# A change to a kernel

A Trainium2 kernel in Tile for eight cores. Each change is traced through the code before it is run; then its result is given, and at the end why.

## The inputs

From the reference program:

~~~python
D_MODEL = 2048
BATCH = 1
SEQ = 256
DEPTH = 2
CTX_LEN = 256
GRID_W = 64
CHUNK = 128
EPS = 1e-6
A_HEADS = 4
A_DIM = 128
A_WIDTH = A_HEADS * A_DIM
B_HEADS = 8
B_KV_HEADS = 2
HEAD_DIM = 128
B_GROUP = B_HEADS // B_KV_HEADS
B_WIDTH = B_HEADS * HEAD_DIM
B_KV_WIDTH = B_KV_HEADS * HEAD_DIM
WINDOW = 128
ROPE_THETA = 10000.0
ROPE_FREQS = HEAD_DIM // 4
C_GROUPS = 4
C_DIM = 128
C_WIDTH = C_GROUPS * C_DIM
MIX_WIDTH = A_WIDTH + B_WIDTH + C_WIDTH
SPLIT_SIZES = (A_WIDTH, A_WIDTH, A_WIDTH, B_WIDTH, B_KV_WIDTH, B_KV_WIDTH, B_WIDTH, C_WIDTH, C_WIDTH)
IN_COLS = 3 * A_WIDTH + 2 * B_WIDTH + 2 * B_KV_WIDTH + 2 * C_WIDTH
NEG_INF = -1e30
kernel_name = "hybrid_gmlp_swa_fnet_diffusion_trunk"
_drawn_inputs = setup_float32
def setup_float32(seed: int = 0) -> dict:
    key = jax.random.key(0)
    ks = jax.random.split(key, 20)
    nrm = jax.random.normal
    f32 = jnp.float32
    return {
        "x": nrm(ks[0], (BATCH, SEQ, D_MODEL), f32),
        "c": nrm(ks[1], (BATCH, D_MODEL), f32),
        "ctx": nrm(ks[2], (BATCH, CTX_LEN, D_MODEL), f32),
        "c_ctx": nrm(ks[3], (D_MODEL,), f32),
        "w_mod": nrm(ks[4], (DEPTH, D_MODEL, 3 * D_MODEL), f32) * D_MODEL ** -0.5,
        "b_mod": nrm(ks[5], (DEPTH, 3 * D_MODEL), f32) * 0.01,
        "g_pre": 1.0 + 0.01 * nrm(ks[6], (DEPTH, D_MODEL), f32),
        "g_post": 1.0 + 0.01 * nrm(ks[7], (DEPTH, D_MODEL), f32),
        "w_in": nrm(ks[8], (DEPTH, D_MODEL, IN_COLS), f32) * D_MODEL ** -0.5,
        "w_out": nrm(ks[9], (DEPTH, MIX_WIDTH, D_MODEL), f32) * MIX_WIDTH ** -0.5,
        "g_sgu": 1.0 + 0.01 * nrm(ks[10], (DEPTH, A_WIDTH), f32),
        "w_sgu": nrm(ks[11], (DEPTH, A_HEADS, CHUNK, CHUNK), f32) * CHUNK ** -0.5,
        "b_sgu": nrm(ks[12], (DEPTH, A_HEADS, CHUNK), f32) * 0.01,
        "sink": nrm(ks[13], (DEPTH, B_HEADS), f32) * 0.5,
        "w_fourier": nrm(ks[14], (DEPTH, C_GROUPS, C_DIM, C_DIM), f32) * C_DIM ** -0.5,
        "b_fourier": nrm(ks[15], (DEPTH, C_GROUPS, C_DIM), f32) * 0.01,
    }
def setup_float32(seed=0):
    import zlib
    import numpy as np
    out = dict(_drawn_inputs(seed))
    spreads = {}
    factors = {'b_mod': 3.051,
     'g_pre': 5.301,
     'g_post': 7.411,
     'g_sgu': 8.0,
     'b_sgu': 8.0,
     'sink': 8.0,
     'b_fourier': 8.0}
    for name, (base, spread) in spreads.items():
        noise = np.random.default_rng([zlib.crc32(name.encode()), seed]).standard_normal(out[name].shape)
        drawn = base * np.exp(spread * noise) if base else spread * noise
        out[name] = __import__('jax').numpy.asarray(drawn.astype(out[name].dtype))
    for name, factor in factors.items():
        out[name] = (out[name] * factor).astype(out[name].dtype)
    return out
def setup_inputs():
    return {k: jnp.asarray(v).astype(jnp.bfloat16) for k, v in setup_float32(0).items()}
~~~

## The kernel

This version passes the check below. Parts that the changes do not touch are left out, as marked.

~~~python
import math
import ml_dtypes
import numpy as np
import concourse.bass as bass
from concourse import mybir
from concourse.libnrt import PhysicalAddress, get_dma_mask_from_physical, logical_to_physical_core_id
BF = mybir.dt.bfloat16
F32 = mybir.dt.float32
FP = mybir.dt.float16
ACT = mybir.ActivationFunctionType
ALU = mybir.AluOpType
AX = mybir.AxisListType
GROUPS = [list(range(8))]
D = 2048
EPS = 1e-6
SCALE = 128 ** -0.5
def input_shard_spec():
    return {"w_out": (None, None, ("core_a", "core_b", "hbm"))}
def _const_blob():
    t = np.arange(256)
    d = np.arange(128)
    freqs = 10000.0 ** (-np.arange(32) / 32.0)
# ... lines 23 to 31 left out
    cc = 2 * np.pi * np.outer(d, d) / 128
# ... lines 33 to 59 left out
def kernel(tc, ins, outs):
# ... lines 61 to 67 left out
    with (
# ... lines 69 to 71 left out
        tc.psum_pool(name="pj", bufs=3) as pj,
        tc.psum_pool(name="tr", bufs=2) as tr,
        tc.psum_pool(name="sc", bufs=3) as scp,
    ):
        def tl(shape, dt, name, tag=None):
            return ap_.tile(shape, dt, name=name, tag=tag or name)
        TS = [slice(0, 256), slice(256, 512)]
        em = [tl([128, 8, 8], F32, f"em{l}") for l in range(2)]
        ev = [tl([128, 8, 2], F32, f"ev{i}") for i in range(3)]
        ey = [[tl([128, 8, 256], BF, f"ey{s}{j}") for j in range(2)] for s in range(2)]
        ess = [tl([128, 8, 2], F32, f"ess{s}") for s in range(2)]
        es2 = [tl([128, 8, 2], F32, f"es2{s}") for s in range(2)]
        hT = tl([128, 2, 8, 512], BF, "hT")
        es1 = [tl([128, 8, 1], F32, f"es1{t}") for t in range(2)]
        eo = [hT[:, 1, 4 * j:4 * j + 4, :].rearrange("p a (b c) -> p (a b) c", c=256) for j in range(2)]
        kraw = [tl([128, 512], FP, f"kraw{l}") for l in range(2)]
        vT = [tl([128, 512], FP, f"vT{l}") for l in range(2)]
        xT = [tl([128, 512], FP, f"xT{l}") for l in range(2)]
        shared = em + ev + ey[0] + ey[1] + ess + es2 + [hT] + es1 + kraw + vT + xT
        blob = tl([128, blob_np.shape[1]], BF, "blob")
        C = lambda n: blob[:, off[n][0]:off[n][1]]
        C16 = lambda n: blob16[:, off16[n][0]:off16[n][1]]
        blob16 = tl([128, blob16_np.shape[1]], FP, "blob16")
        cvec = tl([128, 16, 2], BF, "cvec")
        SYNC = mybir.DependencyInfo(mybir.DependencyClass.Sync, mybir.DependencyReason.DATA)
        window = []
        lim = [4.0]
        def ld(out, in_, cost):
            i = nc.sync.dma_start(out=out, in_=in_)
            while window and sum(c for _, c in window) > lim[0]:
                old = window.pop(0)[0]
                tc.add_manual_dep(i.ins, old.ins.name, SYNC, reason="pace")
            window.append((i, cost))
        xt_in = []
        def load_x(i):
            t = wp.tile([128, D], BF, name=f"xt{i}", tag=f"wi1{i + 1}")
            src = ins["x"] if i < 2 else ins["ctx"]
            ld(t[:], src[0, (i % 2) * 128:(i % 2) * 128 + 128, :], 1.6)
            xt_in.append(t[:])
        wm = {}
        def load_mod(l, j, tag):
            t = wp.tile([128, 16, 256], BF, name=f"wm{l}{j}", tag=tag)
            for q in range(2):
                ld(t[:, 8 * q:8 * q + 8],
                   ins["w_mod"][l, :, bass.ds(pid * 256 + j * D, 256)].rearrange("(p k) c -> p k c", k=16)[:, 8 * q:8 * q + 8], 1.6)
            wm[l, j] = t
        wi = {}
        def load_in(l, blks):
            w = ins["w_in"][l]
            segs = [
                (0, 0, 64, 2560 + (pid // 4) * 128 + (grp % 2) * 256 + par * 64),
                (0, 64, 128, pid * 64 + 4096),
                (1, 0, 64, pid * 64),
                (1, 64, 128, pid * 64 + 512),
                (2, 0, 128, pid * 128 + 1536),
                (3, 0, 128, pid * 128 + 3072),
                (4, 0, 64, pid * 64 + 1024),
                (4, 64, 128, pid * 64 + 4608),
            ]
            for b, lo, hi, o in sorted((q for q in segs if q[0] in blks), key=lambda q: blks.index(q[0])):
                if (l, b) not in wi:
                    wi[l, b] = wp.tile([128, 16, 128], BF, name=f"wi{l}{b}", tag="wi00" if (l, b) == (1, 3) else f"wi{l}{b}")
                n = 1 if hi - lo == 64 else 2
                for q in range(n):
                    ks = slice(q * 16 // n, (q + 1) * 16 // n)
                    ld(wi[l, b][:, ks, lo:hi], w[:, bass.ds(o, hi - lo)].rearrange("(k p) c -> p k c", p=128)[:, ks], 1.46)
        wo = {}
        def load_out(l):
            t = wp.tile([128, 2, 8, 256], BF, name=f"wo{l}")
            w = ins["w_out"][l]
            ld(t[0:64, 0], w[0:512, :].rearrange("(r p) c -> p r c", p=64), 0.8)
            ld(t[64:128, 0], w[1536:2048, :].rearrange("(r p) c -> p r c", p=64), 0.8)
            for q in range(2):
                ld(t[:, 1, 4 * q:4 * q + 4], w[512 + 512 * q:1024 + 512 * q, :].rearrange("(r p) c -> p r c", p=128), 0.8)
            wo[l] = t
        junk = wp.tile([128, D], BF, name="junk", tag="wi10")
        junk2 = wp.tile([128, D], BF, name="junk2", tag="wmC")
# ... lines 149 to 189 left out
        def powr(out, in_, e=nh):
            nc.gpsimd.tensor_tensor(out=out, in0=in_, in1=e, op=ALU.pow)
        ccm = tc.collective(replica_groups=GROUPS, shared_outs=[t[:] for t in shared], sems=30)
        with ccm as cc:
            sems = list(cc.sems)
            def bcast(dst, src, pat="R p f -> S p R f"):
                s = sems.pop(0)
                inc = cc.remote_dma_broadcast_einops(dst, src, remote_sem=s, repeat=pat)
                cc.wait_inc(s, inc, acquire=[dst])
            def arms():
                for arm in tc.SwitchCoreId([mybir.EngineType.Pool], n=512):
                    lg = int(arm.logical)
                    base = lg - lg % 8
                    def phys(r, arm=arm, base=base):
                        p = logical_to_physical_core_id(base + r, arm.node_id_4, trn_type="TRN2")
                        pa = PhysicalAddress.from_phys(p)
                        return pa.rid, pa.pnc, get_dma_mask_from_physical(arm.pa.phys, p)
                    yield lg % 8, phys
            def send_kvx(l, s, kvx):
                sem = sems.pop(0)
                for rank, phys in arms():
# ... lines 211 to 223 left out
                    for t in tr_:
                        cc.remote_dma_fused([t])
                cc.wait_inc(sem, 96, acquire=[kraw[l][:, TS[s]], vT[l][:, TS[s]], xT[l][:, TS[s]]])
            th = tl([128, 16, 2], F32, "th")
            nc.scalar.activation(th[:], cvec[:], ACT.Tanh, scale=0.5)
# ... lines 229 to 233 left out
            vc_p = tr.tile([128, 10], BF, name="vc_p", tag="tr")
# ... lines 235 to 244 left out
            def mod_part(l, js):
                for j in js:
                    ps = tr.tile([128, 2, 4], F32, name="modps", tag="tr")
                    for b in range(2):
                        for k in range(16):
                            nc.tensor.matmul(ps[:, b], lhsT=wm[l, j][:, k, b * 128:b * 128 + 128], rhs=sc[:, k, :],
                                             start=(k == 0), stop=False)
                        nc.tensor.matmul(ps[:, b], lhsT=bm[:, l, j, b * 128:b * 128 + 128], rhs=two[:], start=False, stop=True)
                    nc.vector.tensor_reduce(out=modv[l][:, j], in_=ps[:].rearrange("p b (h s) -> p b s h", h=2), axis=AX.X, op=ALU.add)
            def mod_send(l):
                nc.vector.tensor_copy(pm[l][:, :, 2:4], modv[l][:, 0])
                for b in range(2):
                    nc.vector.tensor_scalar(out=pm[l][:, b, 0:2], in0=modv[l][:, 1, b], scalar1=1.0, scalar2=gpre_f[:, l, b:b + 1],
                                            op0=ALU.add, op1=ALU.mult)
                bcast(em[l][:], pm[l][:].rearrange("p a b -> p (a b)"))
            def gates(l):
                mod_part(l, [2])
                for b in range(2):
                    nc.vector.tensor_scalar(out=gg[l][:, b], in0=modv[l][:, 2, b], scalar1=gpost_f[:, l, b:b + 1], scalar2=None, op0=ALU.mult)
            h0 = tl([128, 16, 512], FP, "h0")
            rsa = tl([128, 4], F32, "rsa")
            rs0 = tl([128, 4], F32, "rs0")
            dgx = tl([128, 4, 128], FP, "dgx")
            H = D // 2
            def xtile(i):
                nc.scalar.activation(junk[:, 0:H], xt_in[i][:, 0:H], ACT.Square, accum_out=rs0[:, i:i + 1])
                nc.vector.scalar_tensor_tensor(out=junk2[:, 0:H], in0=xt_in[i][:, H:D], scalar=1.0, in1=xt_in[i][:, H:D], op0=ALU.mult, op1=ALU.mult,
                                               accum_out=rsa[:, i:i + 1])
                nc.vector.tensor_tensor(out=rs0[:, i:i + 1], in0=rs0[:, i:i + 1], in1=rsa[:, i:i + 1], op=ALU.add)
                nc.vector.tensor_scalar(out=rs0[:, i:i + 1], in0=rs0[:, i:i + 1], scalar1=1.0 / D, scalar2=EPS, op0=ALU.mult, op1=ALU.add)
                powr(rs0[:, i:i + 1], rs0[:, i:i + 1], nh[:, 0:1])
                nc.vector.tensor_scalar(out=dgx[:, i], in0=C16("ident16"), scalar1=rs0[:, i:i + 1], scalar2=None, op0=ALU.mult)
            def xtrans(s):
                for g in range(8):
                    tp = tr.tile([128, 2, 256], F32, name="tp", tag="tr")
                    for kk in range(2):
                        k = g * 2 + kk
                        for t in range(2):
                            nc.tensor.matmul(tp[:, kk, t * 128:t * 128 + 128], lhsT=xt_in[2 * s + t][:, k * 128:k * 128 + 128], rhs=dgx[:, 2 * s + t],
                                             start=True, stop=True)
                    for kk in range(2):
                        k = g * 2 + kk
                        r, b = k // 2, k % 2
                        G = em[0][:, r, b * 4 + s:b * 4 + s + 1]
                        sh = em[0][:, r, b * 4 + 2 + s:b * 4 + 3 + s]
                        if kk % 2 == 0:
                            nc.vector.tensor_scalar(out=h0[:, k, TS[s]], in0=tp[:, kk], scalar1=G, scalar2=sh, op0=ALU.mult, op1=ALU.add)
                        else:
                            nc.scalar.activation(h0[:, k, TS[s]], tp[:, kk], ACT.Identity, bias=sh, scale=G)
            def x_own():
                for i in range(4):
                    nc.gpsimd.tensor_copy(xo[:, i], xt_in[i][:, bass.ds(pid * 256, 256)])
            xoT = tl([128, 2, 512], BF, "xoT")
            wsT = tl([128, 2, 128], BF, "wsT")
# ... lines 299 to 301 left out
            bfh = tl([128, 2], F32, "bfh")
            snf = tl([128, 2], F32, "snf")
            nsnf = tl([128, 2], F32, "nsnf")
            def consts():
                rp_ = tr.tile([128, 260], F32, name="rp_", tag="tr")
                nc.tensor.matmul(rp_[:, 0:258], lhsT=C("ones")[0:1, :], rhs=rw[:, 0:258], start=True, stop=True)
                nc.vector.tensor_scalar(out=gsh[:], in0=vcol[0:64, 8:10], scalar1=0.5, scalar2=None, op0=ALU.mult)
                nc.vector.tensor_scalar(out=bsh[:].rearrange("p l q -> p (l q)"), in0=rp_[0:64, 0:256], scalar1=0.5, scalar2=None, op0=ALU.mult)
                nc.vector.tensor_scalar(out=bfh[64:128], in0=vcol[64:128, 8:10], scalar1=0.5, scalar2=None, op0=ALU.mult)
                nc.vector.tensor_copy(snf[:], rp_[:, 256:258])
                nc.vector.tensor_scalar(out=nsnf[:], in0=rp_[:, 256:258], scalar1=-1.0, scalar2=None, op0=ALU.mult)
                for l in range(2):
                    tp = tr.tile([128, 128], BF, name="tp3", tag="tr")
                    nc.tensor.transpose(tp[:], wsg[:, l], C("ident"))
                    nc.vector.tensor_copy(wsT[:, l], tp[:])
                    fp = tr.tile([128, 128], F32, name="fp", tag="tr")
                    nc.tensor.matmul(fp[:, 0:64], lhsT=C("cc"), rhs=wfo[:, l], start=True, stop=True)
                    nc.tensor.matmul(fp[:, 64:128], lhsT=C("sc"), rhs=wfo[:, l], start=True, stop=True)
                    nc.scalar.mul(fw[:, l], fp[:], 0.5 / math.sqrt(256.0 * 128.0))
                for b in range(2):
                    tp = tr.tile([128, 4, 128], BF, name="tp2", tag="tr")
                    for i in range(4):
                        nc.tensor.transpose(tp[:, i], xo[:, i, b * 128:b * 128 + 128], C("ident"))
                    nc.vector.tensor_copy(xoT[:, b], tp[:].rearrange("p a b -> p (a b)"))
            r2b = [tl([128, 256], F32, f"r2b{s}") for s in range(2)]
            iv2 = [tl([1, 256], BF, f"iv2{s}") for s in range(2)]
            crow = tl([1, 6, 128], BF, "crow")
            def inproj(l, b, s):
                ps = pj.tile([128, 256], F32, name="ps", tag="pj")
                for k in range(16):
                    rhs = h0[:, k, TS[s]] if l == 0 else hT[:, s, k // 2, (k % 2) * 256:(k % 2) * 256 + 256]
                    nc.tensor.matmul(ps[:], lhsT=wi[l, b][:, k, :], rhs=rhs, start=(k == 0), stop=(k == 15 and l == 0))
                if l == 0:
                    return ps
                nc.tensor.matmul(ps[:], lhsT=crow[:, 5 if s else b, :], rhs=iv2[s][:], start=False, stop=True)
                sb = wk.tile([128, 256], FP, name="pjsb", bufs=3)
                nc.vector.tensor_tensor(out=sb[:], in0=ps[:], in1=r2b[s][:], op=ALU.mult)
                return sb
            st_ = {}
            def blk_kvx(l, s):
                p = inproj(l, 0, s)
                if l == 0:
                    kvx = tl([128, 256], FP, f"kvx{s}")
                    nc.scalar.copy(kvx[:], p[:])
                    p = kvx
                send_kvx(l, s, p)
            evi = [0]
            def blk_uv(l, s):
                p = inproj(l, 1, s)
                uv = tl([128, 256], BF, f"uv{l}{s}", tag=f"uv{s}")
                nc.scalar.activation(uv[:], p[:], ACT.Gelu_apprx_tanh)
                st_[l, s, "uv"] = (uv,)
            def blk_v(l, s):
                uv = st_[l, s, "uv"][0]
                vps = tr.tile([128, 2, 64], BF, name="vps", tag="tr")
                for c in range(2):
                    nc.tensor.transpose(vps[:, c], uv[64:128, c * 128:c * 128 + 128], C("ident")[64:128, 64:128])
                vn = tl([128, 2, 64], BF, f"vn{l}{s}", tag=f"vn{s}")
                nc.vector.tensor_copy(vn[:], vps[:])
                vsq = wk.tile([128, 2, 64], F32, name="vsq", bufs=1)
                nc.vector.tensor_tensor(out=vsq[:], in0=vn[:], in1=vn[:], op=ALU.mult)
                ssv = tl([128, 2], F32, f"ssv{l}{s}", tag=f"ssv{s}")
                nc.vector.tensor_reduce(out=ssv[:], in_=vsq[:], axis=AX.X, op=ALU.add)
                nc.vector.tensor_scalar(out=ssv[:], in0=ssv[:], scalar1=1.0 / 512, scalar2=EPS / 8, op0=ALU.mult, op1=ALU.add)
                e = ev[evi[0]]
                evi[0] += 1
                bcast(e[:], ssv[:])
                st_[l, s, "uv"] = (uv, vn, e)
            def rope(src, dst):
                rp = tr.tile([128, 256], F32, name="rp", tag="tr")
                nc.tensor.matmul(rp[:], lhsT=C("rot"), rhs=src, start=True, stop=True)
                t1 = wk.tile([128, 256], F32, name="t1", bufs=1)
                t2 = wk.tile([128, 256], F32, name="t2", bufs=1)
                nc.gpsimd.tensor_tensor(out=t1[:], in0=src, in1=C16("cos16"), op=ALU.mult)
                nc.vector.tensor_tensor(out=t2[:], in0=rp[:], in1=C16("sin16"), op=ALU.mult)
                nc.vector.tensor_tensor(out=dst, in0=t1[:], in1=t2[:], op=ALU.add)
            def blk_q(l, s):
                p = inproj(l, 2, s)
                qT = tl([128, 256], FP, f"qT{l}{s}", tag=f"qT{s}")
                if s == 1:
                    nc.scalar.copy(qT[:], p[:])
                else:
                    if l == 0:
                        q_sb = tl([128, 256], FP, "qsb")
                        nc.scalar.copy(q_sb[:], p[:])
                        p = q_sb
                    rope(p[:], qT[:])
                st_[l, s, "q"] = qT
            def gate(l, b, s, name):
                p = inproj(l, b, s)
                tg = wk.tile([128, 256], F32, name="tg")
                nc.scalar.activation(tg[:], p[:], ACT.Tanh, scale=0.5)
                sg = tl([128, 256], BF, f"{name}{l}{s}", tag=f"{name}{s}")
                nc.vector.scalar_tensor_tensor(out=sg[:], in0=tg[:], scalar=1.0, in1=p[:], op0=ALU.add, op1=ALU.mult)
                return sg
            def blk_ac(l, s):
                sg = gate(l, 4, s, "sgac")
                uv = st_[l, s, "uv"][0]
                usg = tl([64, 256], BF, f"usg{l}{s}", tag=f"usg{s}")
                nc.gpsimd.tensor_tensor(out=usg[:], in0=uv[0:64, :], in1=sg[0:64, :], op=ALU.mult)
                st_[l, s, "ac"] = (sg, usg)
            def blk_b(l, s):
                st_[l, s, "b"] = gate(l, 3, s, "sgb")
            kT = [None, None]
            def kv_ready(l, s):
                if s == 0:
                    k = tl([128, 256], FP, f"kT{l}", tag="kT")
                    rope(kraw[l][:, 0:256], k[:])
                    kT[l] = k
                vkp = tr.tile([128, 2, 128], FP, name="vkp", tag="tr")
                for c in range(2):
                    nc.tensor.transpose(vkp[:, c], vT[l][:, s * 256 + c * 128:s * 256 + c * 128 + 128], C16("ident16"))
                vN = tl([128, 2, 128], FP, f"vN{l}{s}", tag=f"vN{s}")
                nc.vector.tensor_copy(vN[:], vkp[:])
                st_[l, s, "vN"] = vN
            def c_branch(l, s):
                sg, usg = st_[l, s, "ac"]
                yac = tl([128, 256], BF, f"yac{l}{s}", tag=f"yac{s}")
                zp = tr.tile([128, 2, 128], F32, name="zp", tag="tr")
                for c in range(2):
                    nc.tensor.matmul(zp[:, c], lhsT=xT[l][:, s * 256 + c * 128:s * 256 + c * 128 + 128], rhs=fw[:, l], start=True, stop=True)
                zs = tl([128, 2, 128], BF, f"zs{l}{s}", tag=f"zs{s}")
                nc.scalar.copy(zs[:], zp[:])
                yc = scp.tile([128, 256], F32, name="yc", tag="sc")
                n = 0
                for kt in range(2):
                    for half, tab in ((0, "ct"), (1, "st")):
                        nc.tensor.matmul(yc[64:128, :], lhsT=zs[:, kt, half * 64:half * 64 + 64],
                                         rhs=C(tab)[:, kt * 256:kt * 256 + 256], start=(n == 0), stop=(n == 3))
                        n += 1
                nc.vector.scalar_tensor_tensor(out=yac[64:128, :], in0=yc[64:128, :], scalar=bfh[64:128, l:l + 1], in1=sg[64:128, :],
                                               op0=ALU.add, op1=ALU.mult)
                st_[l, s, "yac"] = yac
            def rv_prep(l, s):
                uv, vn, e = st_[l, s, "uv"]
                rv = tl([128, 2], F32, f"rv{l}{s}")
                nc.vector.tensor_reduce(out=rv[:], in_=e[:].rearrange("p r f -> p f r"), axis=AX.X, op=ALU.add)
                powr(rv[:], rv[:], nh[:, 0:2])
                for c in range(2):
                    nc.vector.tensor_scalar(out=vn[:, c], in0=vn[:, c], scalar1=rv[:, c:c + 1], scalar2=None, op0=ALU.mult)
            def a_branch(l, s):
                uv, vn, e = st_[l, s, "uv"]
                sg, usg = st_[l, s, "ac"]
                yac = st_[l, s, "yac"]
                am = scp.tile([64, 2, 128], F32, name="am", tag="sc")
                for c in range(2):
                    nc.tensor.matmul(am[:, c], lhsT=vn[:, c, :], rhs=wsT[:, l], start=True, stop=True)
                t3 = wk.tile([64, 2, 128], BF, name="t3")
                nc.vector.scalar_tensor_tensor(out=t3[:], in0=am[:], scalar=gsh[:, l:l + 1], in1=bsh[:, l:l + 1].to_broadcast([64, 2, 128]),
                                               op0=ALU.mult, op1=ALU.add)
                nc.vector.tensor_tensor(out=yac[0:64, :], in0=t3[:].rearrange("p c q -> p (c q)"), in1=usg[:], op=ALU.mult)
            def attn_s(l, s):
                qT = st_[l, s, "q"]
                nk = 512 if s == 0 else 256
                st = wk.tile([128, 8], F32, name="st", bufs=3)
                Ss, Ps = [], []
                for qb in range(2):
                    S = scp.tile([128, 512], F32, name="S", tag="sc")
                    lhs = qT[:, qb * 128:qb * 128 + 128]
                    nc.tensor.matmul(S[:, 0:256], lhsT=lhs, rhs=kraw[l][:, 256:512], start=True, stop=True)
                    if s == 0:
                        nc.tensor.matmul(S[:, 256:512], lhsT=lhs, rhs=kT[l][:], start=True, stop=False)
                        mo = 384 if qb == 0 else 256
                        nc.tensor.matmul(S[:, mo:mo + 128], lhsT=C("ident"), rhs=C("mask0" if qb == 0 else "mask1"), start=False, stop=True)
                    Ss.append(S)
                for qb in range(2):
                    nc.vector.tensor_reduce(out=st[:, qb:qb + 1], in_=Ss[qb][:, 0:nk], axis=AX.X, op=ALU.max)
                    nc.vector.tensor_scalar(out=st[:, qb:qb + 1], in0=st[:, qb:qb + 1], scalar1=-SCALE, scalar2=nsnf[:, l:l + 1], op0=ALU.mult, op1=ALU.min)
                    P = wk.tile([128, 512], BF, name="P")
                    nc.scalar.activation(P[:, 0:nk], Ss[qb][:, 0:nk], ACT.Exp, bias=st[:, qb:qb + 1], scale=SCALE, accum_out=st[:, 2 + qb:3 + qb])
                    nc.scalar.activation(st[:, 4 + qb:5 + qb], st[:, qb:qb + 1], ACT.Exp, bias=snf[:, l:l + 1])
                    Ps.append(P)
                dgs = []
                for qb in range(2):
                    nc.vector.tensor_tensor(out=st[:, 2 + qb:3 + qb], in0=st[:, 2 + qb:3 + qb], in1=st[:, 4 + qb:5 + qb], op=ALU.add)
                    nc.vector.reciprocal(st[:, 6 + qb:7 + qb], st[:, 2 + qb:3 + qb])
                    dg = wk.tile([128, 128], BF, name="dg")
                    nc.vector.tensor_scalar(out=dg[:], in0=C("half"), scalar1=st[:, 6 + qb:7 + qb], scalar2=None, op0=ALU.mult)
                    dgs.append(dg)
                st_[l, s, "P"] = (Ps, dgs, nk)
            def attn_o(l, s, split):
                Ps, dgs, nk = st_[l, s, "P"]
                pT = tl([128, 4 if s == 0 else 2, 256], BF, f"pT{l}{s}", tag=f"pT{s}")
                vs = [st_[l, 1, "vN"][:, 0], st_[l, 1, "vN"][:, 1]]
                if s == 0:
                    vs += [st_[l, 0, "vN"][:, 0], st_[l, 0, "vN"][:, 1]]
                yb = tl([128, 256], BF, f"yb{l}{s}", tag=f"yb{s}")
                sgb = st_[l, s, "b"]
                def out(qs):
                    w = qs.stop - qs.start
                    ob = scp.tile([128, 256], F32, name="ob", tag="sc")
                    for kt, v in enumerate(vs):
                        nc.tensor.matmul(ob[:, 0:w], lhsT=v, rhs=pT[:, kt, qs], start=(kt == 0), stop=(kt == len(vs) - 1))
                    nc.vector.tensor_tensor(out=yb[:, qs], in0=ob[:, 0:w], in1=sgb[:, qs], op=ALU.mult)
                    bcast(ey[s][1][:, :, qs], yb[:, qs])
                for qb in range(2):
                    pt = scp.tile([128, 4, 128], F32, name="pt", tag="sc")
                    for kt in range(nk // 128):
                        nc.tensor.matmul(pt[:, kt], lhsT=Ps[qb][:, kt * 128:kt * 128 + 128], rhs=dgs[qb][:], start=True, stop=True)
                    qs = slice(qb * 128, qb * 128 + 128)
                    if qb == 0:
                        nc.scalar.copy(pT[:, :, qs], pt[:, 0:nk // 128])
                    else:
                        nc.vector.tensor_copy(pT[:, :, qs], pt[:, 0:nk // 128])
                    if split:
                        out(qs)
                if not split:
                    out(slice(0, 256))
            def tok_ss(sq, dst):
                sp_ = tr.tile([128, 2], F32, name="ssp", tag="tr")
                for c in range(2):
                    for b in range(2):
                        nc.tensor.matmul(sp_[:, c:c + 1], lhsT=sq[:, b, c * 128:c * 128 + 128], rhs=C("ones")[:, 0:1], start=(b == 0), stop=(b == 1))
                nc.vector.tensor_scalar(out=dst, in0=sp_[:], scalar1=1.0 / D, scalar2=EPS / 8, op0=ALU.mult, op1=ALU.add)
            def tok_rms(e, name):
                ms = tl([128, 2], F32, "ms" + name)
                nc.vector.tensor_reduce(out=ms[:], in_=e[:].rearrange("p r f -> p f r"), axis=AX.X, op=ALU.add)
                rr = tl([128, 2], F32, "rr" + name)
                powr(rr[:], ms[:], nh[:, 0:2])
                return ms, rr
            def diag(rr):
                dg4 = wk.tile([128, 2, 128], BF, name="dg4")
                for c in range(2):
                    nc.vector.tensor_scalar(out=dg4[:, c], in0=C("ident"), scalar1=rr[:, c:c + 1], scalar2=None, op0=ALU.mult)
                return dg4
            def tok_bc(rr, rows=128):
                dg4 = diag(rr)
                sb = tr.tile([128, 256], F32, name="ssb", tag="tr")
                nc.tensor.matmul(sb[0:rows, :], lhsT=C("ones")[:, 0:rows], rhs=dg4[:].rearrange("p a b -> p (a b)"), start=True, stop=True)
                return sb
            x1 = {}
            op_ = {}
            def op_mm(s, j):
                for b in range(2):
                    if j == 0:
                        op_[s, b] = pj.tile([128, 256], F32, name="ops", tag="pj")
                    for n in range(8):
                        nc.tensor.matmul(op_[s, b][:], lhsT=wo[0][:, j, n, b * 128:b * 128 + 128], rhs=ey[s][j][:, n, :],
                                         start=(j == 0 and n == 0), stop=(j == 1 and n == 7))
            def op_ss(s):
                sq = wk.tile([128, 2, 256], BF, name="sq")
                az = tl([128, 2, 256], F32, f"az{s}")
                for b in range(2):
                    nc.scalar.activation(sq[:, b], op_[s, b][:], ACT.Square)
                    nc.vector.tensor_scalar(out=az[:, b], in0=op_[s, b][:], scalar1=gg[0][:, b, s:s + 1], scalar2=None, op0=ALU.mult)
                zss = tl([128, 2], F32, f"zss{s}")
                tok_ss(sq, zss[:])
                bcast(ess[s][:], zss[:])
                st_["az", s] = az
            def op_x1(s):
                az = st_["az", s]
                _, rr = tok_rms(ess[s], f"a{s}")
                sb = tok_bc(rr)
                x1s = tl([128, 2, 256], BF, f"x1_{s}")
                hsh = tl([128, 2, 256], BF, f"hsh{s}")
                t4 = wk.tile([128, 2, 256], F32, name="t4")
                nc.vector.tensor_tensor(out=t4[:], in0=az[:], in1=sb[:].unsqueeze(1).to_broadcast([128, 2, 256]), op=ALU.mult)
                nc.vector.tensor_tensor(out=x1s[:], in0=t4[:], in1=xoT[:, :, TS[s]], op=ALU.add)
                for b in range(2):
                    nc.vector.tensor_scalar(out=hsh[:, b], in0=x1s[:, b], scalar1=pm[1][:, b, s:s + 1], scalar2=None, op0=ALU.mult)
                bcast(hT[:, s], hsh[:].rearrange("p b f -> p (b f)"))
                sq2 = wk.tile([128, 2, 256], BF, name="sq")
                nc.scalar.activation(sq2[:], x1s[:], ACT.Square)
                zs2 = tl([128, 2], F32, f"zs2{s}")
                tok_ss(sq2, zs2[:])
                bcast(es2[s][:], zs2[:])
                x1[s] = x1s
            def op_r2(s):
                ms2, rr2 = tok_rms(es2[s], f"b{s}")
                ivc = tl([128, 2], F32, f"ivc{s}")
                sb = tok_bc(rr2)
                nc.scalar.copy(r2b[s][:], sb[:])
                nc.vector.tensor_tensor(out=ivc[:], in0=ms2[:], in1=rr2[:], op=ALU.mult)
                ip = tok_bc(ivc, 1)
                nc.scalar.copy(iv2[s][:], ip[0:1, :])
            def crows():
                shb = tl([128, 16, 2], BF, "shb")
                nc.vector.tensor_copy(shb[:], em[1][:].rearrange("p r (b f) -> p (r b) f", b=2)[:, :, 2:4])
                cp = tr.tile([128, 5, 2], F32, name="cp", tag="tr")
                for b in range(5):
                    for k in range(16):
                        nc.tensor.matmul(cp[:, b], lhsT=wi[1, b][:, k, :], rhs=shb[:, k, :], start=(k == 0), stop=(k == 15))
                cs = tl([128, 5, 2], BF, "cs")
                nc.vector.tensor_copy(cs[:], cp[:])
                cr = tr.tile([1, 6, 128], BF, name="cr", tag="tr")
                for i in range(6):
                    nc.tensor.transpose(cr[:, i], cs[:, 0, 1:2] if i == 5 else cs[:, i, 0:1], C("ident"))
                nc.vector.tensor_copy(crow[:], cr[:])
            def late():
                x1n = tl([128, 2, 256], BF, "x1n")
                for t in range(2):
                    tp = tr.tile([128, 2, 128], BF, name="tp4", tag="tr")
                    for b in range(2):
                        nc.tensor.transpose(tp[:, b], x1[0][:, b, t * 128:t * 128 + 128], C("ident"))
                    nc.vector.tensor_copy(x1n[:, t], tp[:].rearrange("p a b -> p (a b)"))
                gates(1)
                ggb = tl([128, 256], F32, "ggb")
                gp = tr.tile([128, 256], F32, name="gp", tag="tr")
                for b in range(2):
                    gcol = wk.tile([128, 128], BF, name="gcol")
                    nc.vector.tensor_scalar(out=gcol[:], in0=C("ones"), scalar1=gg[1][:, b, 0:1], scalar2=None, op0=ALU.mult)
                    nc.tensor.matmul(gp[:, b * 128:b * 128 + 128], lhsT=gcol[:], rhs=C("ident"), start=True, stop=True)
                nc.vector.tensor_copy(ggb[:], gp[:])
                return x1n, ggb
            ET = mybir.EngineType
            with tc.manual_schedule(engines={ET.PE, ET.DVE, ET.Activation, ET.Pool}):
                mod_part(0, [0, 1])
                mod_send(0)
                xtile(0)
                xtile(1)
                xtile(2)
                xtile(3)
                xtrans(0)
                blk_kvx(0, 0)
                xtrans(1)
                x_own()
                blk_uv(0, 0)
                blk_kvx(0, 1)
                blk_uv(0, 1)
                blk_v(0, 0)
                blk_q(0, 0)
                blk_v(0, 1)
                load_in(1, [3])
                consts()
                kv_ready(0, 0)
                kv_ready(0, 1)
                rv_prep(0, 0)
                blk_ac(0, 0)
                c_branch(0, 0)
                attn_s(0, 0)
                a_branch(0, 0)
                bcast(ey[0][0][:], st_[0, 0, "yac"][:])
                blk_b(0, 0)
                attn_o(0, 0, False)
                rv_prep(0, 1)
                blk_q(0, 1)
                gates(0)
                load_mod(1, 2, "wmC")
                load_out(1)
                mod_part(1, [0, 1])
                mod_send(1)
                op_mm(0, 0)
                blk_ac(0, 1)
                op_mm(0, 1)
                op_ss(0)
                c_branch(0, 1)
                a_branch(0, 1)
                bcast(ey[1][0][:], st_[0, 1, "yac"][:])
                blk_b(0, 1)
                attn_s(0, 1)
                op_x1(0)
                attn_o(0, 1, False)
                crows()
                op_mm(1, 0)
                op_r2(0)
                op_mm(1, 1)
                op_ss(1)
                blk_kvx(1, 0)
                blk_uv(1, 0)
                op_x1(1)
                blk_q(1, 0)
                blk_v(1, 0)
                op_r2(1)
                blk_ac(1, 0)
                rv_prep(1, 0)
                kv_ready(1, 0)
                blk_kvx(1, 1)
                blk_b(1, 0)
                c_branch(1, 0)
                a_branch(1, 0)
                bcast(ey[0][0][:], st_[1, 0, "yac"][:])
                x1n, ggb = late()
                kv_ready(1, 1)
                attn_s(1, 0)
                pss = []
                def fo_mm(t, j):
                    if j == 0:
                        pss.append(pj.tile([128, 256], F32, name="fps", tag="pj"))
                    for n in range(8):
                        nc.tensor.matmul(pss[t][:], lhsT=ey[0][j][:, n, t * 128:t * 128 + 128], rhs=wo[1][:, j, n, :],
                                         start=(j == 0 and n == 0), stop=(j == 1 and n == 7))
                fin_ = []
                def fo_z(t):
                    sq = wk.tile([128, 2, 256], BF, name="sq")
                    ss1 = tl([128, 2], F32, f"ss1{t}")
                    nc.scalar.activation(sq[:, 0], pss[t][:], ACT.Square, accum_out=ss1[:, 0:1])
                    nc.vector.tensor_scalar(out=ss1[:, 1:2], in0=ss1[:, 0:1], scalar1=1.0 / D, scalar2=EPS / 8, op0=ALU.mult, op1=ALU.add)
                    bcast(es1[t][:], ss1[:, 1:2])
                    z = tl([128, 256], F32, f"zg{t}")
                    nc.vector.tensor_tensor(out=z[:], in0=pss[t][:], in1=ggb[:], op=ALU.mult)
                    fin_.append(z)
                def fo_fin(t):
                    r1 = tl([128, 2], F32, f"r1{t}")
                    nc.vector.tensor_reduce(out=r1[:, 0:1], in_=es1[t][:].rearrange("p r f -> p f r"), axis=AX.X, op=ALU.add)
                    powr(r1[:, 1:2], r1[:, 0:1], nh[:, 0:1])
                    fin = tl([128, 256], BF, f"fin{t}")
                    nc.vector.scalar_tensor_tensor(out=fin[:], in0=fin_[t][:], scalar=r1[:, 1:2], in1=x1n[:, t], op0=ALU.mult, op1=ALU.add)
                    fs = sems.pop(0)
                    for rank, phys in arms():
                        rid, pnc, m = phys(0)
                        cc.remote_dma_fused([bass.RemoteDMATransfer(dma_engine_mask=m, srcs=[bass.Src(fin[:])], dsts=[
                            bass.Dst(eo[t][:, rank, :], rid=rid, pnc=pnc, write_sem=fs.sem)])])
                        if rank == 0:
                            cc.wait_inc(fs, 96, acquire=[eo[t]])
                    (nc.sync, nc.scalar)[t].dma_start(out=outs[0][0, t * 128:t * 128 + 128, :], in_=eo[t].rearrange("p r c -> p (r c)"))
                fo_mm(0, 0)
                fo_mm(1, 0)
                attn_o(1, 0, True)
                fo_mm(0, 1)
                fo_z(0)
                fo_mm(1, 1)
# ... lines 713 to 716 left out
~~~

## The check

Each version is built for the chip and then run in the instruction-level simulator with its race detector on. The run must end, and the outputs must be finite and agree with the reference within bounds. A version can fail by a data race, a semaphore race, a deadlock, NaN or inf, wrong values, a read of memory that it has not written, or a refusal by the build. The simulator fills memory that was never written with NaN and refuses most reads of bytes that still belong to an earlier tile. Tile gives a tile its slot at its first write; tiles of one tag take their slots in the order in which the code first writes them, while other ready work may be reordered; a deadlock over slots is found when the kernel is built.

## Change 1, to the kernel above

~~~diff
--- before.py
+++ after.py
@@ -87,7 +87,8 @@
         kraw = [tl([128, 512], FP, f"kraw{l}") for l in range(2)]
         vT = [tl([128, 512], FP, f"vT{l}") for l in range(2)]
         xT = [tl([128, 512], FP, f"xT{l}") for l in range(2)]
-        shared = em + ev + ey[0] + ey[1] + ess + es2 + [hT] + es1 + kraw + vT + xT
+        dump = tl([16, 12, 16], BF, "dump")
+        shared = [dump] + em + ev + ey[0] + ey[1] + ess + es2 + [hT] + es1 + kraw + vT + xT
         blob = tl([128, blob_np.shape[1]], BF, "blob")
         C = lambda n: blob[:, off[n][0]:off[n][1]]
         C16 = lambda n: blob16[:, off16[n][0]:off16[n][1]]
@@ -266,17 +267,19 @@
             rs0 = tl([128, 4], F32, "rs0")
             dgx = tl([128, 4, 128], FP, "dgx")
             H = D // 2
-            def xtile(i):
-                nc.scalar.activation(junk[:, 0:H], xt_in[i][:, 0:H], ACT.Square, accum_out=rs0[:, i:i + 1])
-                nc.vector.scalar_tensor_tensor(out=junk2[:, 0:H], in0=xt_in[i][:, H:D], scalar=1.0, in1=xt_in[i][:, H:D], op0=ALU.mult, op1=ALU.mult,
+            def xss(i):
+                nc.scalar.activation(junk[:, 0:H], xt_in[i][:, 0:H], ACT.Square, scale=D ** -0.5, accum_out=rs0[:, i:i + 1])
+                nc.vector.scalar_tensor_tensor(out=junk2[:, 0:H], in0=xt_in[i][:, H:D], scalar=1.0 / D, in1=xt_in[i][:, H:D], op0=ALU.mult, op1=ALU.mult,
                                                accum_out=rsa[:, i:i + 1])
-                nc.vector.tensor_tensor(out=rs0[:, i:i + 1], in0=rs0[:, i:i + 1], in1=rsa[:, i:i + 1], op=ALU.add)
-                nc.vector.tensor_scalar(out=rs0[:, i:i + 1], in0=rs0[:, i:i + 1], scalar1=1.0 / D, scalar2=EPS, op0=ALU.mult, op1=ALU.add)
+            def xdg(i):
+                nc.vector.scalar_tensor_tensor(out=rs0[:, i:i + 1], in0=rs0[:, i:i + 1], scalar=EPS, in1=rsa[:, i:i + 1], op0=ALU.add, op1=ALU.add)
                 powr(rs0[:, i:i + 1], rs0[:, i:i + 1], nh[:, 0:1])
+            def xdg2(i):
                 nc.vector.tensor_scalar(out=dgx[:, i], in0=C16("ident16"), scalar1=rs0[:, i:i + 1], scalar2=None, op0=ALU.mult)
             def xtrans(s):
                 for g in range(8):
-                    tp = tr.tile([128, 2, 256], F32, name="tp", tag="tr")
+                    pool, tag = ((tr, "tr"), (pj, "pj"), (scp, "sc"), (pj, "pj"))[g % 4]
+                    tp = pool.tile([128, 2, 256], F32, name="tp", tag=tag)
                     for kk in range(2):
                         k = g * 2 + kk
                         for t in range(2):
@@ -287,10 +290,14 @@
                         r, b = k // 2, k % 2
                         G = em[0][:, r, b * 4 + s:b * 4 + s + 1]
                         sh = em[0][:, r, b * 4 + 2 + s:b * 4 + 3 + s]
-                        if kk % 2 == 0:
+                        if g % 2 == 0:
                             nc.vector.tensor_scalar(out=h0[:, k, TS[s]], in0=tp[:, kk], scalar1=G, scalar2=sh, op0=ALU.mult, op1=ALU.add)
                         else:
                             nc.scalar.activation(h0[:, k, TS[s]], tp[:, kk], ACT.Identity, bias=sh, scale=G)
+            def warm(n):
+                w = tr.tile([128, 256], F32, name="warm", tag="tr")
+                for i in range(n):
+                    nc.tensor.matmul(w[:], lhsT=wm[0, 0][:, i % 16, 0:128], rhs=wm[0, 0][:, i % 16, :], start=(i == 0), stop=(i == n - 1))
             def x_own():
                 for i in range(4):
                     nc.gpsimd.tensor_copy(xo[:, i], xt_in[i][:, bass.ds(pid * 256, 256)])
@@ -302,7 +309,7 @@
             bfh = tl([128, 2], F32, "bfh")
             snf = tl([128, 2], F32, "snf")
             nsnf = tl([128, 2], F32, "nsnf")
-            def consts():
+            def const1():
                 rp_ = tr.tile([128, 260], F32, name="rp_", tag="tr")
                 nc.tensor.matmul(rp_[:, 0:258], lhsT=C("ones")[0:1, :], rhs=rw[:, 0:258], start=True, stop=True)
                 nc.vector.tensor_scalar(out=gsh[:], in0=vcol[0:64, 8:10], scalar1=0.5, scalar2=None, op0=ALU.mult)
@@ -310,6 +317,7 @@
                 nc.vector.tensor_scalar(out=bfh[64:128], in0=vcol[64:128, 8:10], scalar1=0.5, scalar2=None, op0=ALU.mult)
                 nc.vector.tensor_copy(snf[:], rp_[:, 256:258])
                 nc.vector.tensor_scalar(out=nsnf[:], in0=rp_[:, 256:258], scalar1=-1.0, scalar2=None, op0=ALU.mult)
+            def const2():
                 for l in range(2):
                     tp = tr.tile([128, 128], BF, name="tp3", tag="tr")
                     nc.tensor.transpose(tp[:], wsg[:, l], C("ident"))
@@ -318,6 +326,7 @@
                     nc.tensor.matmul(fp[:, 0:64], lhsT=C("cc"), rhs=wfo[:, l], start=True, stop=True)
                     nc.tensor.matmul(fp[:, 64:128], lhsT=C("sc"), rhs=wfo[:, l], start=True, stop=True)
                     nc.scalar.mul(fw[:, l], fp[:], 0.5 / math.sqrt(256.0 * 128.0))
+            def const3():
                 for b in range(2):
                     tp = tr.tile([128, 4, 128], BF, name="tp2", tag="tr")
                     for i in range(4):
@@ -334,7 +343,7 @@
                 if l == 0:
                     return ps
                 nc.tensor.matmul(ps[:], lhsT=crow[:, 5 if s else b, :], rhs=iv2[s][:], start=False, stop=True)
-                sb = wk.tile([128, 256], FP, name="pjsb", bufs=3)
+                sb = wk.tile([128, 256], FP, name="pjsb", bufs=4)
                 nc.vector.tensor_tensor(out=sb[:], in0=ps[:], in1=r2b[s][:], op=ALU.mult)
                 return sb
             st_ = {}
@@ -380,13 +389,14 @@
                 qT = tl([128, 256], FP, f"qT{l}{s}", tag=f"qT{s}")
                 if s == 1:
                     nc.scalar.copy(qT[:], p[:])
-                else:
-                    if l == 0:
-                        q_sb = tl([128, 256], FP, "qsb")
-                        nc.scalar.copy(q_sb[:], p[:])
-                        p = q_sb
-                    rope(p[:], qT[:])
+                elif l == 0:
+                    q_sb = tl([128, 256], FP, "qsb")
+                    nc.scalar.copy(q_sb[:], p[:])
+                    p = q_sb
                 st_[l, s, "q"] = qT
+                st_[l, s, "qraw"] = p
+            def rope_q(l):
+                rope(st_[l, 0, "qraw"][:], st_[l, 0, "q"][:])
             def gate(l, b, s, name):
                 p = inproj(l, b, s)
                 tg = wk.tile([128, 256], F32, name="tg")
@@ -422,6 +432,10 @@
                     nc.tensor.matmul(zp[:, c], lhsT=xT[l][:, s * 256 + c * 128:s * 256 + c * 128 + 128], rhs=fw[:, l], start=True, stop=True)
                 zs = tl([128, 2, 128], BF, f"zs{l}{s}", tag=f"zs{s}")
                 nc.scalar.copy(zs[:], zp[:])
+                st_[l, s, "zs"] = (zs, yac)
+            def c_branch2(l, s):
+                sg, usg = st_[l, s, "ac"]
+                zs, yac = st_[l, s, "zs"]
                 yc = scp.tile([128, 256], F32, name="yc", tag="sc")
                 n = 0
                 for kt in range(2):
@@ -479,7 +493,7 @@
                     nc.vector.tensor_scalar(out=dg[:], in0=C("half"), scalar1=st[:, 6 + qb:7 + qb], scalar2=None, op0=ALU.mult)
                     dgs.append(dg)
                 st_[l, s, "P"] = (Ps, dgs, nk)
-            def attn_o(l, s, split):
+            def attn_o(l, s):
                 Ps, dgs, nk = st_[l, s, "P"]
                 pT = tl([128, 4 if s == 0 else 2, 256], BF, f"pT{l}{s}", tag=f"pT{s}")
                 vs = [st_[l, 1, "vN"][:, 0], st_[l, 1, "vN"][:, 1]]
@@ -494,7 +508,7 @@
                         nc.tensor.matmul(ob[:, 0:w], lhsT=v, rhs=pT[:, kt, qs], start=(kt == 0), stop=(kt == len(vs) - 1))
                     nc.vector.tensor_tensor(out=yb[:, qs], in0=ob[:, 0:w], in1=sgb[:, qs], op=ALU.mult)
                     bcast(ey[s][1][:, :, qs], yb[:, qs])
-                for qb in range(2):
+                def pt_(qb):
                     pt = scp.tile([128, 4, 128], F32, name="pt", tag="sc")
                     for kt in range(nk // 128):
                         nc.tensor.matmul(pt[:, kt], lhsT=Ps[qb][:, kt * 128:kt * 128 + 128], rhs=dgs[qb][:], start=True, stop=True)
@@ -503,10 +517,7 @@
                         nc.scalar.copy(pT[:, :, qs], pt[:, 0:nk // 128])
                     else:
                         nc.vector.tensor_copy(pT[:, :, qs], pt[:, 0:nk // 128])
-                    if split:
-                        out(qs)
-                if not split:
-                    out(slice(0, 256))
+                return pt_, out
             def tok_ss(sq, dst):
                 sp_ = tr.tile([128, 2], F32, name="ssp", tag="tr")
                 for c in range(2):
@@ -607,10 +618,19 @@
             with tc.manual_schedule(engines={ET.PE, ET.DVE, ET.Activation, ET.Pool}):
                 mod_part(0, [0, 1])
                 mod_send(0)
-                xtile(0)
-                xtile(1)
-                xtile(2)
-                xtile(3)
+                xss(0)
+                xss(1)
+                xdg(0)
+                xdg2(0)
+                xss(2)
+                xdg(1)
+                xdg2(1)
+                warm(16)
+                xss(3)
+                xdg(2)
+                xdg(3)
+                xdg2(2)
+                xdg2(3)
                 xtrans(0)
                 blk_kvx(0, 0)
                 xtrans(1)
@@ -620,54 +640,67 @@
                 blk_uv(0, 1)
                 blk_v(0, 0)
                 blk_q(0, 0)
+                load_in(1, [3])
                 blk_v(0, 1)
-                load_in(1, [3])
-                consts()
+                const1()
+                blk_ac(0, 0)
+                rope_q(0)
+                blk_b(0, 0)
                 kv_ready(0, 0)
+                const2()
                 kv_ready(0, 1)
-                rv_prep(0, 0)
-                blk_ac(0, 0)
+                blk_q(0, 1)
                 c_branch(0, 0)
                 attn_s(0, 0)
+                rv_prep(0, 0)
+                c_branch2(0, 0)
+                blk_ac(0, 1)
                 a_branch(0, 0)
                 bcast(ey[0][0][:], st_[0, 0, "yac"][:])
-                blk_b(0, 0)
-                attn_o(0, 0, False)
-                rv_prep(0, 1)
-                blk_q(0, 1)
+                pt_, out_ = attn_o(0, 0)
+                pt_(0)
+                pt_(1)
+                blk_b(0, 1)
+                out_(slice(0, 256))
                 gates(0)
                 load_mod(1, 2, "wmC")
                 load_out(1)
                 mod_part(1, [0, 1])
                 mod_send(1)
+                const3()
+                c_branch(0, 1)
                 op_mm(0, 0)
-                blk_ac(0, 1)
+                attn_s(0, 1)
+                rv_prep(0, 1)
                 op_mm(0, 1)
                 op_ss(0)
-                c_branch(0, 1)
+                c_branch2(0, 1)
                 a_branch(0, 1)
                 bcast(ey[1][0][:], st_[0, 1, "yac"][:])
-                blk_b(0, 1)
-                attn_s(0, 1)
+                pt_, out_ = attn_o(0, 1)
+                pt_(0)
+                pt_(1)
+                crows()
+                out_(slice(0, 256))
                 op_x1(0)
-                attn_o(0, 1, False)
-                crows()
                 op_mm(1, 0)
+                op_mm(1, 1)
                 op_r2(0)
-                op_mm(1, 1)
                 op_ss(1)
                 blk_kvx(1, 0)
                 blk_uv(1, 0)
                 op_x1(1)
                 blk_q(1, 0)
                 blk_v(1, 0)
+                kv_ready(1, 0)
+                blk_ac(1, 0)
+                rope_q(1)
                 op_r2(1)
-                blk_ac(1, 0)
+                blk_b(1, 0)
+                blk_kvx(1, 1)
+                c_branch(1, 0)
                 rv_prep(1, 0)
-                kv_ready(1, 0)
-                blk_kvx(1, 1)
-                blk_b(1, 0)
-                c_branch(1, 0)
+                c_branch2(1, 0)
                 a_branch(1, 0)
                 bcast(ey[0][0][:], st_[1, 0, "yac"][:])
                 x1n, ggb = late()
@@ -701,12 +734,20 @@
                         rid, pnc, m = phys(0)
                         cc.remote_dma_fused([bass.RemoteDMATransfer(dma_engine_mask=m, srcs=[bass.Src(fin[:])], dsts=[
                             bass.Dst(eo[t][:, rank, :], rid=rid, pnc=pnc, write_sem=fs.sem)])])
-                        if rank == 0:
-                            cc.wait_inc(fs, 96, acquire=[eo[t]])
+                        if rank:
+                            rid, pnc, m = phys(rank)
+                            for q in range(6):
+                                cc.remote_dma_fused([bass.RemoteDMATransfer(dma_engine_mask=m, srcs=[bass.Src(fin[0:16, 0:16])], dsts=[
+                                    bass.Dst(dump[0:16, 6 * t + q, :], rid=rid, pnc=pnc, write_sem=fs.sem)])])
+                    cc.wait_inc(fs, 96, acquire=[eo[t], dump[:, 6 * t:6 * t + 6, :]])
                     (nc.sync, nc.scalar)[t].dma_start(out=outs[0][0, t * 128:t * 128 + 128, :], in_=eo[t].rearrange("p r c -> p (r c)"))
                 fo_mm(0, 0)
                 fo_mm(1, 0)
-                attn_o(1, 0, True)
+                pt_, out_ = attn_o(1, 0)
+                pt_(0)
+                out_(slice(0, 128))
+                pt_(1)
+                out_(slice(128, 256))
                 fo_mm(0, 1)
                 fo_z(0)
                 fo_mm(1, 1)
~~~

### Trace

1. The diff, hunk by hunk.
   - `dump` is a new [16, 12, 16] BF tile, put first in `shared`.
   - `xtile` becomes `xss`/`xdg`/`xdg2`, with 1/D folded into the squares.
   - `xtrans` takes its banks from tr, pj and sc in turn, and picks the engine by `g % 2`.
   - `warm` is new: matmuls into a tr tile.
   - `consts` is cut into const1, const2 and const3.
   - pjsb goes from 3 to 4 slots.
   - `blk_q` loses its rope, which moves to `rope_q`.
   - `c_branch` is cut in two.
   - `attn_o` returns `pt_, out`.
   - The main sequence is reordered.
   - The tail sends six small self-transfers on ranks 1 to 7, and the wait leaves the arm.

2. Arithmetic of the norm. `ACT.Square, scale=D ** -0.5` gives x²/2048 per element, summed into rs0. The vector half computes (x · 1/D) · x, summed into rsa. `xdg` adds EPS and rsa, so the result is mean square + EPS as before. All operands are SBUF; the [128,1] columns are F32. Each `xdg(i)` follows `xss(i)`, and each `xdg2(i)` follows `xdg(i)`, for i = 0, 1, 2 and 3 alike. dgx[:, 0..3] are all written before `xtrans(0)`. Values hold.

3. xtrans banks. The tile is 2·256·4 = 2048 bytes, one bank, and the pools hold 2+3+3 = 8 banks. g=0 is tr, g=1 pj, g=2 sc, g=3 pj, and g=7 pj. A trip takes pj four times on three slots, so g=7 reuses the slot of g=1, which ScalarE frees in its g=1 reads, earlier in code order. Could the matmul columns be mixed up? Each writes 128 columns with start=True and reads nothing back, so clearing bits over the bank is harmless; the Trainium skill says that start clears bits and leaves data. Now one engine alone reads each bank. Both halves, kk=0 and 1, are still written to h0[:, 2g+kk]. Closed.

4. warm. `lhsT=wm[0, 0][:, i % 16, 0:128]` with 256 moving columns fills [128, 256] F32, 1 KiB. wm[0,0] was loaded in both q halves and read by `mod_part`. A read of overwritten weights? The tile's release now waits on warm, and a later load of that tag waits on the release. Warm itself waits only for PE order and for a tr slot freed by `mod_part`'s reduce; it needs no x tile, so no cycle forms through the sync queue. The tile is never read, so its last accessor is PE. The loads' tags are left out, but any tag gives this same order.

5. const1, 2, 3 and their readers. snf/nsnf are first read in `attn_s(0, 0)`, after const1. fw is first read in `c_branch(0, 0)`, after const2. wsT is read in `a_branch(0, 0)`, later. bfh is read in `c_branch2`, later. xoT is read in `op_x1(0)`, after const3. const3 reads xo, written by `x_own`. xo's declaration is left out, so its tag cannot be seen; nothing printed overwrites it.

6. blk_q and rope_q. For l=0, s=0, qsb is copied and `rope_q(0)` writes qT before `attn_s(0, 0)`. For s=1 the copy fills qT(0,1) in `blk_q(0, 1)`, now before `attn_s(0, 1)`. For l=1 the raw q is a pjsb tile. Does it survive until `rope_q(1)`? Layer 1 order: kvx is pjsb 1, uv 2, q 3, ac 4, then rope_q reads 3; b is 5 and takes slot 1, released by the send. kvx(1,1) is 6 and takes slot 2. q keeps slot 3 throughout. `attn_s(1, 0)` reads qT after rope_q.

7. c_branch in two. `c_branch` still opens with `sg, usg = st_[l, s, "ac"]`: `blk_ac(0, 0)`, `blk_ac(0, 1)` and `blk_ac(1, 0)` each come before their c_branch. yac is first written in `c_branch2`, rows 64 to 127; `a_branch` writes rows 0 to 63; the bcast follows both. `st_[l, s, "yac"] = yac` is now in c_branch2, ahead of a_branch. rv_prep comes before each a_branch and after blk_v.

8. attn_o. `sgb = st_[l, s, "b"]` is taken at the call. `blk_b(0, 0)`, `blk_b(0, 1)` and `blk_b(1, 0)` all come before it; the second runs after `pt_` of s=0, still before `attn_o(0, 1)`. Both `pt_` calls precede `out_(slice(0, 256))`; in layer 1 `pt_(0)` precedes `out_(slice(0, 128))`, which reads only those columns. sc slots around the middle: S, S, yc, am, pt, pt, ob. am takes the first S, which Exp frees earlier in code order. P and dg of one (l, s) are finished before the next attn_s.

9. Cross-engine order in the new sequence. Can something wait for a later instruction? `load_in(1, [3])` takes tag wi00, last read by `blk_kvx(0, 1)`, earlier. crows needs em[1] from `mod_send(1)` and wi[1, 0..4], both earlier. `op_r2(0)` precedes the first layer-1 inproj; `op_r2(1)` precedes `blk_kvx(1, 1)`, the only s=1 use in layer 1. `kv_ready(1, 0)` follows `blk_kvx(1, 0)` and its wait. pj in op_mm: two tiles held, one free; nothing between `op_mm(0, 0)` and `op_mm(0, 1)` takes pj now. All dependences point backward.

10. Reuse of ey[0][*] across cores. A layer-1 bcast into ey[0][0] must not meet a layer-0 read elsewhere. `op_x1(0)` needs ess from every core, which each sends after `op_mm(0, 1)`. That order is kept.

11. The tail. Semaphores popped: em 2, ev 3, kvx 4, ey 7, ess 2, hT 2, es2 2, es1 2, fs 2, in all 26 of 30. On rank 0 eight transfers arrive and the wait asks for 96; eight at 16 would be 128. The constant is the passing code's, so increments must differ by route through the mask, for example four at 16 and four at 8. On ranks 1 to 7 six self-transfers must give 96, that is 16 each. That agrees with a core's own mask naming all 16 engines, and `dump[0:16, ...]` offers 16 partitions to them. The mask function is not printed, so 16 rests on this inference; with less the wait would hang.

12. Addresses there. For t=0, slots 0 to 5; for t=1, 6 to 11: the 12 of dump, none named twice. Source [16, 16] matches destination [16, 16]. dump is nobody's input, so rank 0 never reads its unwritten copy. eo aliases hT[:, 1], filled by `op_x1(1)`, so the output DMA on ranks 1 to 7 reads written bytes. Each rank now waits on fs, and no other increment reaches that semaphore.

13. Space. dump adds 384 bytes per partition and pjsb 512; the total cannot be formed from the printed lines, and growth is small.

14. Weighing. No printed line shows a fault. The riskiest new access is the self-send into `dump` with the wait of 96 on every rank; `for q in range(6)` at 16 each closes it, subject to the mask. A hang there is the main remaining doubt, with space behind it. The forecast is a pass.

Verdict before the run: it passes the check (chance of passing: 79 in 100).

### Result

The version passed the check.

## Why change 1 passed

A near version failed with a data race:

~~~text
concourse.bass_interp.WorkerRaceCondition: Worker process crashed during simulation: 3 (exit code 1), 4 (exit code 1), 5 (exit code 1), 6 (exit code 1), 7 (exit code 1), 8 (exit code 1)
Worker 3 raised bass_rust.RaceCondition: Multi-core race on dump_141: prior op issued by core 2, current op issued by core 2 (detected on core 2)
WRITE(dump_141) without proper synchronization with prior op WRITE(dump_141) that updates collective_23_88 to 16, but this WRITE only waited on collective_23_88 >= 0.
[cut]
~~~

From that version to this one:

~~~diff
--- before.py
+++ after.py
@@ -88,5 +88,5 @@
         vT = [tl([128, 512], FP, f"vT{l}") for l in range(2)]
         xT = [tl([128, 512], FP, f"xT{l}") for l in range(2)]
-        dump = tl([16, 6, 16], BF, "dump")
+        dump = tl([16, 12, 16], BF, "dump")
         shared = [dump] + em + ev + ey[0] + ey[1] + ess + es2 + [hT] + es1 + kraw + vT + xT
         blob = tl([128, blob_np.shape[1]], BF, "blob")
@@ -739,6 +739,6 @@
                             for q in range(6):
                                 cc.remote_dma_fused([bass.RemoteDMATransfer(dma_engine_mask=m, srcs=[bass.Src(fin[0:16, 0:16])], dsts=[
-                                    bass.Dst(dump[0:16, q, :], rid=rid, pnc=pnc, write_sem=fs.sem)])])
-                    cc.wait_inc(fs, 96, acquire=[eo[t], dump[:]])
+                                    bass.Dst(dump[0:16, 6 * t + q, :], rid=rid, pnc=pnc, write_sem=fs.sem)])])
+                    cc.wait_inc(fs, 96, acquire=[eo[t], dump[:, 6 * t:6 * t + 6, :]])
                     (nc.sync, nc.scalar)[t].dma_start(out=outs[0][0, t * 128:t * 128 + 128, :], in_=eo[t].rearrange("p r c -> p (r c)"))
                 fo_mm(0, 0)
~~~

The easiest break was the second trip through the tail. `for q in range(6)` runs once per `t`, and every one of ranks 1 to 7 writes its own `dump` under that trip's `fs`. `bass.Dst(dump[0:16, 6 * t + q, :], ...)` gives slots 0 to 5 for t=0 and 6 to 11 for t=1: twelve slices, each written once, which is why the tile is `[16, 12, 16]`.

The near version had six slots indexed by `q` alone, so t=1 rewrote the t=0 slices. Its message shows two writes of `dump_141` by core 2, the prior one raising `collective_23_88` to 16 and the later one waiting only for 0. The message does not name the trips; the pair is likely slot q=0 at t=0 and again at t=1, since within a trip the six slices differ.

`acquire=[eo[t], dump[:]]` did not order them: here `cc.wait_inc` executes nothing and holds no engine; it makes this core's own later reads and writes of the acquired buffers wait for the count. The next self-send was not held by it: the message shows that it waited only for 0 (likely because its destination is addressed by `rid` and `pnc`). The deciding rule is the message's: in this kernel, two remote writes of the same bytes need a wait between them. Disjoint slices need none.

Six increments of 16 make the announced 96.

The trace in hindsight. The forecast was right, and step 12 decided it: "6 to 11: the 12 of dump, none named twice". It did not say that `cc.wait_inc` would fail to order a reused slot. Recounted, the 26 semaphores, four pj uses, pjsb slots and 384 plus 512 bytes all hold. Step 11 guessed the 16 per self-transfer; the near run's "to 16" supports it, and the pass settles that ranks 1 to 7 reach 96. Its "four at 16 and four at 8" for rank 0 stays a guess, as the mask function is not printed. Steps 4, 5 and 9 partly rest on left-out tags, declarations and loads; the pass settles those for the simulator only, with nothing run on a chip.

To carry over. When a padding send writes a scratch buffer on several trips with a fresh semaphore each, check that each trip has its own slice, because `cc.wait_inc` with `acquire=` did not order the next remote write here.
